# A change to a kernel

A Trainium2 kernel in raw Bass. Each change is traced through the code before it is run; then its result is given, and at the end why.

## The inputs

From the reference program:

~~~python
D_MODEL = 1024
BATCH = 1
SEQ = 1024
DEPTH = 1
MEM_LEN = 256
D_MIX = D_MODEL
SB_HEAD_DIM = 64
SB_WIDTH = D_MIX // 2
SB_HEADS = SB_WIDTH // SB_HEAD_DIM
POOL_WIDTH = D_MIX - SB_WIDTH
POOL_WINDOWS = (2, 4, 8, 16)
POOL_GROUPS = len(POOL_WINDOWS)
POOL_GROUP_DIM = POOL_WIDTH // POOL_GROUPS
IN_COLS = 3 * SB_WIDTH + POOL_WIDTH
Q_BLOCK = 128
MEM_HEADS = 4
MEM_HEAD_DIM = D_MODEL // MEM_HEADS
D_FF = 256 * ((8 * D_MODEL // 3 + 255) // 256)
FFN_RESIDUAL_WEIGHT = 0.5
EPS = 1e-6
kernel_name = "hybrid_stickbreaking_pool_macaron_layer"
_drawn_inputs = setup_inputs
def setup_inputs(seed: int = 0) -> dict:
    key = jax.random.key(seed)
    ks = jax.random.split(key, 24)
    def dense(k, shape, fan_in):
        return jax.random.normal(k, shape, jnp.float32) * fan_in ** -0.5
    def gain(k, shape):
        return 1.0 + 0.02 * jax.random.normal(k, shape, jnp.float32)
    L, D = DEPTH, D_MODEL
    return {
        "x": jax.random.normal(ks[0], (BATCH, SEQ, D), jnp.float32),
        "mem": jax.random.normal(ks[1], (BATCH, MEM_LEN, D), jnp.float32),
        "ffn1_norm": gain(ks[2], (L, D)),
        "ffn1_w_gate": dense(ks[3], (L, D, D_FF), D),
        "ffn1_w_up": dense(ks[4], (L, D, D_FF), D),
        "ffn1_w_down": dense(ks[5], (L, D_FF, D), D_FF),
        "mix_norm": gain(ks[6], (L, D)),
        "w_in": dense(ks[7], (L, D, IN_COLS), D),
        "w_pool": dense(ks[8], (L, POOL_GROUPS, POOL_GROUP_DIM, POOL_GROUP_DIM), POOL_GROUP_DIM),
        "pool_scale": gain(ks[9], (L, POOL_WIDTH)),
        "w_out": dense(ks[10], (L, D_MIX, D), D_MIX),
        "mem_q_norm": gain(ks[11], (L, D)),
        "mem_kv_norm": gain(ks[12], (L, D)),
        "mem_w_q": dense(ks[13], (L, D, D), D),
        "mem_w_kv": dense(ks[14], (L, D, 2 * D), D),
        "mem_w_o": dense(ks[15], (L, D, D), D),
        "ffn2_norm": gain(ks[16], (L, D)),
        "ffn2_w_gate": dense(ks[17], (L, D, D_FF), D),
        "ffn2_w_up": dense(ks[18], (L, D, D_FF), D),
        "ffn2_w_down": dense(ks[19], (L, D_FF, D), D_FF),
        "final_norm": gain(ks[20], (D,)),
    }
def setup_inputs(seed=0):
    import zlib
    import numpy as np
    out = dict(_drawn_inputs(seed))
    spreads = {}
    factors = {'ffn1_norm': 6.43,
     'mix_norm': 4.202,
     'pool_scale': 5.936,
     'mem_q_norm': 8.0,
     'mem_kv_norm': 8.0,
     'ffn2_norm': 22.798,
     'final_norm': 8.691}
    for name, (base, spread) in spreads.items():
        noise = np.random.default_rng([zlib.crc32(name.encode()), seed]).standard_normal(out[name].shape)
        drawn = base * np.exp(spread * noise) if base else spread * noise
        out[name] = __import__('jax').numpy.asarray(drawn.astype(out[name].dtype))
    for name, factor in factors.items():
        out[name] = (out[name] * factor).astype(out[name].dtype)
    return out
~~~

## The kernel

This version passes the check below. Parts that the changes do not touch are left out, as marked.

~~~python
from contextlib import ExitStack
import concourse.bass as bass
from concourse import mybir
ALU = mybir.AluOpType
ACT = mybir.ActivationFunctionType
F32 = mybir.dt.float32
F32R = mybir.dt.float32r
AX_X = mybir.AxisListType.X
P = 128
HALF = 512
EPS = 1e-6
POOL_WINDOWS = (2, 4, 8, 16)
PAD = max(POOL_WINDOWS)
def layer_program(nc, x, mem, ffn1_norm, ffn1_w_gate, ffn1_w_up, ffn1_w_down, mix_norm, w_in, w_pool,
                  pool_scale, w_out, mem_q_norm, mem_kv_norm, mem_w_q, mem_w_kv, mem_w_o,
                  ffn2_norm, ffn2_w_gate, ffn2_w_up, ffn2_w_down, final_norm, out):
    _, SEQ, D = x.shape
    MEM = mem.shape[1]
    F = ffn1_w_gate.shape[2]
    DC = D // P
    TC = SEQ // P
    HT = HALF // P
# ... lines 23 to 25 left out
    SBW = D // 2
    HEADS = SBW // 64
# ... lines 28 to 31 left out
    NG = len(POOL_WINDOWS)
# ... lines 33 to 37 left out
    with ctx:
        def sb(name, shape, dt=F32, into=ctx):
            return into.enter_context(nc.sbuf_tensor(name, shape, dt))
        def sem(name):
            return ctx.enter_context(nc.semaphore(name))
# ... lines 43 to 64 left out
        std = sb("std", [P, 8, HT])
# ... lines 66 to 83 left out
        silu, h_sum, gain_all, y_row, y_sq = (ffn_bufs[n] for n in ("silu", "h_sum", "gain_all", "y_row", "y_sq"))
# ... lines 85 to 117 left out
        q_stack, k_hi2, k_lo2 = r1["q_stack"], r1["k_hi2"], r1["k_lo2"]
# ... lines 119 to 126 left out
        stage_hi, stage_lo = r4["stage_hi"], r4["stage_lo"]
        beta, rest, aT_hi, aT_lo = r3["beta"], r4["rest"], r4["aT_hi"], r4["aT_lo"]
        mv_hi, mv_lo, prob, pT_hi, pT_lo = r4["mv_hi"], r4["mv_lo"], r4["prob"], r4["pT_hi"], r4["pT_lo"]
        mstat = sb("mstat", [P, 2, 4, HT])
        mvar = sb("mvar", [P, 8, MC])
        fstat = sb("fstat", [P, 8, TC])
        q_spill_hi = nc.dram_tensor("q_spill_hi", [SBW, SEQ], F32).ap()
        q_spill_lo = nc.dram_tensor("q_spill_lo", [SBW, SEQ], F32).ap()
        k_spill_hi = nc.dram_tensor("k_spill_hi", [SBW, SEQ], F32).ap()
        k_spill_lo = nc.dram_tensor("k_spill_lo", [SBW, SEQ], F32).ap()
        ps = ctx.enter_context(nc.psum_tensor("ps", [P, 8, HALF], F32))
        s_const, s_counts = sem("s_const"), sem("s_counts")
        s_rows_in = sem("s_rows_in")
        s_gains_ps, s_gains = sem("s_gains_ps"), sem("s_gains")
        s_x_in = [sem(f"s_x_in{t}") for t in range(TC)]
        s_row_sq = sem("s_row_sq")
        s_xt_ps = sem("s_xt_ps")
        s_xt, s_xt_a = sem("s_xt"), sem("s_xt_a")
        s_sq, s_ssq, s_tot, s_var, s_std = sem("s_sq"), sem("s_ssq"), sem("s_tot"), sem("s_var"), sem("s_std")
        s_chain, s_diag, s_bc = sem("s_chain"), sem("s_diag"), sem("s_bc")
        s_xn_tmp, s_xn_hi, s_xn = sem("s_xn_tmp"), sem("s_xn_hi"), sem("s_xn")
        class Ffn:
            def __init__(self, tag, gate, up, down, norm):
                self.gate, self.up, self.down = gate[0], up[0], down[0]
                self.norm = norm
                (self.gate_in, self.up_in, self.down_in,
# ... lines 153 to 156 left out
                 self.out_done, self.out_free) = (
                    sem(f"{tag}_{n}") for n in (
# ... lines 159 to 165 left out
        a_in = [sem("a_in0"), sem("a_in1")]
        a_hi, a_lo = sem("a_hi"), sem("a_lo")
        a_half = sem("a_half")
        a_out, a_ehi, a_free = sem("a_out"), sem("a_ehi"), sem("a_free")
        s_wsum, s_pooled, s_pads, s_pchain, s_dchain = (
            sem("s_wsum"), sem("s_pooled"), sem("s_pads"), sem("s_pchain"), sem("s_dchain"))
        s_wp_in, s_wp_hi, s_wp = sem("s_wp_in"), sem("s_wp_hi"), sem("s_wp")
        s_pl_hi, s_pl = sem("s_pl_hi"), sem("s_pl")
        s_spill = [sem("s_spill0"), sem("s_spill1")]
        s_stack = [sem("s_stack0"), sem("s_stack1")]
        s_z, s_sig, s_mask, s_scan = sem("s_z"), sem("s_sig"), sem("s_mask"), sem("s_scan")
        s_a, s_a_far = sem("s_a"), sem("s_a_far")
        s_aT_ps, s_aT_hi, s_aT = sem("s_aT_ps"), sem("s_aT_hi"), sem("s_aT")
        s_o, s_o_hi, s_o_free = sem("s_o"), sem("s_o_hi"), sem("s_o_free")
        b_in = [sem("b_in0"), sem("b_in1")]
        b_hi, b_lo = sem("b_hi"), sem("b_lo")
        b_half = sem("b_half")
        b_out, b_ehi, b_free = sem("b_out"), sem("b_ehi"), sem("b_free")
        s_mem_in, s_mem_sq, s_mem_chain, s_mem_scaled = (
            sem("s_mem_in"), sem("s_mem_sq"), sem("s_mem_chain"), sem("s_mem_scaled"))
        s_memT_ps, s_memT_tmp, s_memT_hi, s_memT = (
            sem("s_memT_ps"), sem("s_memT_tmp"), sem("s_memT_hi"), sem("s_memT"))
# ... lines 188 to 197 stand in the diff
            return slice(half * HALF, (half + 1) * HALF)
        def cols(w, n):
            return w[:, n * P:(n + 1) * P].rearrange("(c p) m -> p c m", p=P)
        def wide_cols(w, n):
            rows = slice((n % 2) * D // 2, (n % 2 + 1) * D // 2)
            return w[rows, (n // 2) * 2 * P:(n // 2 + 1) * 2 * P].rearrange("(e p) m -> p e m", p=P)
        def wide(buf, slot):
            return buf[:, slot].rearrange("p c m -> p (c m)").rearrange("p (e m) -> p e m", m=2 * P)
        def plain(ap):
            return ap.bitcast(F32)
        POOL_FIRST, POOL_AMONG = 4, ((0, 1), (1, 2), (2, 4))
        wi = w_in[0]
        A_TILES = [("q", 0), ("k", 0), ("u", 0), ("q", 1), ("u", 1), ("k", 1), ("u", 2), ("q", 2), ("u", 3),
                   ("k", 2), ("v", 0), ("v", 1), ("v", 2), ("v", 3), ("q", 3), ("k", 3)]
        a_column = {"q": 0, "k": SBW, "v": 2 * SBW, "u": 3 * SBW}
        a_units, a_work, a_empty, a_done, u_done = [], [("pair", 0, 0), ("pair", 1, 2)], [], [], []
        for half in range(2):
            for n in range(2):
                a_units.append((*A_TILES[n], half))
                a_empty.append(("unit", len(a_units) - 1))
                if half:
                    a_empty.append(("split", n + 2))
                    a_done.append(len(a_units))
        late = []
        for n, (kind, j) in enumerate(A_TILES):
# ... lines 223 to 225 left out
            if kind == "v":
                a_work.append(("wide", n, k))
                parts = range(TC) if j % 2 else ()
# ... lines 229 to 233 left out
            a_done.append(len(a_units) if parts else None)
            if n + 2 < len(A_TILES):
                a_empty.append(("split", n + 2))
            a_empty += late
            late = [("mean", j)] if kind == "u" else []
            if kind == "u":
                u_done.append(len(a_units))
        A_PROJ = len(a_units)
        a_units += [("pool", g, half) for g in range(NG) for half in range(2)]
        pool_first = range(A_PROJ, A_PROJ + POOL_FIRST)
        pool_among = [range(A_PROJ + POOL_FIRST + a, A_PROJ + POOL_FIRST + b) for a, b in POOL_AMONG]
        a_empty += [("unit", k) for k in pool_first]
        a_slot, slot = [], 0
        for kind, _, _ in a_units:
            a_slot.append(slot)
            slot = 1 - slot if kind in ("q", "k") else slot
        a_bank, a_after, a_hi_of, ring, holds = [], [], [], 0, {}
        for k, (kind, j, part) in enumerate(a_units):
            if kind == "v":
                bank = (part + 4) % TC
# ... lines 254 to 278 left out
            B_STEPS += [("S", 0, h)] + tiles("q1", HD * h, HD * h + 1) + [("T", 0, h)]
            B_STEPS += tiles("q1", HD * h + 1, HD * (h + 1)) + [("PV", 0, h)]
        for h in range(MHEADS):
            B_STEPS += [("S", 1, h)] + tiles("o0", HD * h, HD * h + 1) + [("T", 1, h)]
# ... lines 283 to 291 left out
        for step in B_STEPS:
# ... lines 293 to 302 left out
        def tail_steps(q):
            steps = [("hi", 0), ("hi", 1)]
            for k in range(2 * DC):
                steps.append(("add", k))
# ... lines 307 to 309 left out
                    steps += [("tot", q), ("var", q), ("diag", q)]
                if k == DC + 5:
                    steps.append(("bc", q))
                if k >= DC + 6:
# ... lines 314 to 319 stand in the diff
        for m in range(M):
            i = 2 * PAIR_ORDER[m % TC // 2] + m % 2
            turns_before.append(turns_before[-1] + i // 4 + 1)
        def tile_at(m):
            return m // TC, 2 * PAIR_ORDER[m % TC // 2] + m % 2
        def pair_at(w):
            return w // (TC // 2), PAIR_ORDER[w % (TC // 2)]
# ... lines 327 to 346 left out
        def _(sp):
            def x_load(t):
                sp.dma_start(x_rows[:, t, :], x[0, t * P:(t + 1) * P, :]).then_inc(s_x_in[t], 16)
            for t in range(HT):
                x_load(t)
            def ffn_loads(F_, between=None):
                def gate_up(c, first=False):
                    if not first:
                        sp.wait_ge(F_.gate_lo, c)
                    sp.dma_start(gate_raw[:], F_.gate[:, bass.ds(c * P, P)]
                                 .rearrange("(c p) m -> p c m", p=P)).then_inc(F_.gate_in, 16)
                    if not first:
                        sp.wait_ge(F_.up_lo, c)
                    sp.dma_start(up_raw[:], F_.up[:, bass.ds(c * P, P)]
                                 .rearrange("(c p) m -> p c m", p=P)).then_inc(F_.up_in, 16)
                def down(c, first=False):
                    if not first:
                        sp.wait_ge(F_.down_lo, c)
                    sp.dma_start(down_raw[:], F_.down[bass.ds(c * P, P), :]).then_inc(F_.down_in, 16)
# ... lines 366 to 371 left out
                with sp.Fori(0, FC - 3) as it:
                    gate_up(it + 3)
                    down(it + 1)
                sp.wait_ge(F_.gate_lo, FC)
                sp.dma_start(gate_raw[:].rearrange("p c m -> p (c m)"),
                             F_.down[(FC - 2) * P:(FC - 1) * P, :]).then_inc(F_.gate_in, 16)
                sp.wait_ge(F_.up_lo, FC)
# ... lines 379 to 384 stand in the diff
                    sp.wait_ge(f1.out_done, 2 * DC * GROUPS)
                    sp.dma_start(wp_raw[:], w_pool[0].rearrange("g p m -> p g m")).then_inc(s_wp_in, 16)
                for k, (kind, j, half) in enumerate(a_units[:A_PROJ]):
                    if n >= 4 and n != 5 and kind in ("q", "k") and (
                            k < 4 if n == 4 else A_TILES[n - 4] == (kind, j)):
                        to_hi, to_lo = (q_spill_hi, q_spill_lo) if kind == "q" else (k_spill_hi, k_spill_lo)
                        sp.wait_ge(a_free, k + 1)
                        slot = a_slot[k]
                        sp.dma_start(to_hi[j * P:(j + 1) * P, tok(half)],
                                     plain(stage_hi[:, slot])).then_inc(s_spill[slot], 16)
                        sp.dma_start(to_lo[j * P:(j + 1) * P, tok(half)],
                                     plain(stage_lo[:, slot])).then_inc(s_spill[slot], 16)
                if n < len(A_TILES):
                    kind, j = A_TILES[n]
                    if n >= 2:
                        sp.wait_ge(a_lo, n - 1)
                    if kind == "v":
                        src, to = wide_cols(wi[:, a_column["v"]:], j), wide(wa_raw, n % 2)
# ... lines 403 to 420 stand in the diff
                    sp.wait_ge(b_lo, n - 1)
                if kind == "mv":
                    sp.dma_start(wide(wb_raw, n % 2), wide_cols(mem_v, j)).then_inc(b_in[n % 2], 16)
                else:
                    sp.dma_start(wb_raw[:, n % 2], cols(b_source[kind], j)).then_inc(b_in[n % 2], 16)
                if n == 1:
                    sp.wait_ge(s_o, W)
                    for c in range(MC):
                        sp.dma_start(mem_rows[:, c, :], mem[0, c * P:(c + 1) * P, :]).then_inc(s_mem_in, 16)
            sp.wait_ge(s_S, 2 * MHEADS)
            sp.wait_ge(b_free, b_first[pv_step(2 * MHEADS - 1)] + HD)
            ffn_loads(f2)
            sp.wait_ge(b_out, n_units)
            sp.dma_start(gain_all[:], final_norm.rearrange("(a d) -> a d", a=1)
                         .broadcast_to([P, D])).then_inc(s_fin_in, 16)
            for t in range(TC):
                sp.wait_ge(s_y, t + 1)
                sp.dma_start(out[0, t * P:(t + 1) * P, :], y_row[:, t % 2, :]).then_inc(s_out[t % 2], 16)
            for slot in range(2):
                sp.wait_ge(s_out[slot], 16 * TC // 2)
        @block.gpsimd
        def _(pool):
# ... lines 443 to 449 left out
            for raw, hi, lo_, landed, split, done in (
                    (up_raw, up_hi, up_lo, f1.up_in, f1.up_hi, f1.up_lo),):
                pool.wait_ge(split, 1)
                pool.tensor_tensor(lo_[:], raw[:], plain(hi[:]), ALU.subtract).then_inc(done, 1)
            def sum_squares(q, c):
# ... lines 455 to 459 left out
                if c == 1:
                    if q >= 4:
                        pool.wait_ge(s_tot, q - 3)
                    pool.tensor_tensor(total, sq[:, 0], sq[:, 1], ALU.add).then_inc(s_ssq, 2)
                else:
                    pool.wait_ge(s_ssq, nth)
                    pool.tensor_tensor(total, total, sq[:, nth % 2], ALU.add).then_inc(s_ssq, 1)
# ... lines 467 to 474 left out
            for g, w in enumerate(POOL_WINDOWS):
# ... lines 476 to 479 left out
                while step < w:
                    dst = (s0, s1)[k % 2]
                    ins = pool.tensor_tensor(dst[:, PAD:], src[:, PAD:], src[:, PAD - step:PAD + SEQ - step],
                                             ALU.add)
# ... lines 484 to 513 left out
        def _(pe):
# ... lines 515 to 518 left out
            def norm_tot(q):
                pe.wait_ge(s_ssq, DC * (q - 1))
                half = q % 2
                for j in range(HT):
                    mm = pe.matmul(ps[:, half, 2 * j:2 * j + 2],
                                   ssq[:, half * HALF + j * P:half * HALF + (j + 1) * P],
                                   ones[:, 0:2], start=True, stop=True)
                mm.then_inc(s_tot, 1)
# ... lines 527 to 529 left out
            def pair(ways, ready, norm, together, between={}):
                def chunk(w, d):
                    to, hi, lo, done, half = ways[w]
                    mm = three(to, hi(d), lo(d), act_hi[:, d, tok(half)], act_lo[:, d, tok(half)],
                               d == 0, d == DC - 1)
                    if d == DC - 1:
                        mm.then_inc(done, 1)
# ... lines 537 to 550 left out
            def x_turn(t, c, bank, last):
                mm = pe.transpose(ps[:, bank, (t % HT) * P:(t % HT + 1) * P],
                                  x_rows[:, t, c * P:(c + 1) * P], ident[:])
                if last:
                    mm.then_inc(s_xt_ps, 1)
# ... lines 556 to 561 left out
            rows = GP + NG
            pe.transpose(ps[:, 0, 0:rows], gain_rows[:], ident[0:rows, 0:rows]).then_inc(s_gains_ps, 1)
            pe.wait_ge(s_xt_a, X_BY_ACT.index(BC_BANK[0]) + 1)
            norm_bc(0)
            def x_turns(lo_, hi_):
                for c in range(lo_, hi_):
# ... lines 568 to 570 left out
                    else:
                        pe.wait_ge(s_xt_a, HT + c - 3)
# ... lines 573 to 576 left out
            def ffn(F_, final):
                def product(c, which, half):
# ... lines 579 to 583 left out
                    for d in range(DC):
                        mm = three(ps[:, 2 * which + half, :], whi[:, d, :], wlo[:, d, :],
                                   act_hi[:, d, tok(half)], act_lo[:, d, tok(half)], d == 0, d == DC - 1)
                    mm.then_inc(done, 1)
# ... lines 588 to 591 left out
                def down(g, parity):
                    pe.wait_ge(F_.down_lo, 2 * g + 2)
                    pe.wait_ge(F_.h_lo, 4 * g + 4)
                    for k in range(2 * DC):
                        half, d = divmod(k, DC)
                        pe.wait_ge(F_.out_free, 2 * DC * g + k + 1)
                        for s in range(2):
                            blk = slice(d * P, (d + 1) * P)
                            mm = three(ps[:, 4 + k % 4, :], down_hi[:, s, blk], down_lo[:, s, blk],
                                       h_hi[:, 2 * parity + s, tok(half)], h_lo[:, 2 * parity + s, tok(half)],
                                       s == 0, s == 1)
                        mm.then_inc(F_.out_done, 1)
# ... lines 604 to 609 left out
                if F_.norm == 0:
# ... lines 611 to 616 left out
                    pe.wait_ge(s_xt_a, HT + 6)
# ... lines 618 to 630 left out
                def output(k):
                    half, d = divmod(k, DC)
                    pe.wait_ge(F_.out_free, LAST + k + 1)
                    for s, (whi, wlo) in enumerate(((gate_hi, gate_lo), (up_hi, up_lo))):
                        mm = three(ps[:, 4 + k % 4, :], whi[:, d, :], wlo[:, d, :],
                                   h_hi[:, s, tok(half)], h_lo[:, s, tok(half)], s == 0, s == 1)
                    mm.then_inc(F_.out_done, 1)
                if final:
# ... lines 639 to 642 left out
                    for t in range(HT, TC):
                        y_turn(t)
                else:
                    for step in tail_steps(2):
                        if step[0] == "add":
                            output(step[1])
                        elif step[0] == "tot":
                            norm_tot(step[1])
                        elif step[0] == "bc":
# ... lines 652 to 661 stand in the diff
            def a_emptied(k):
                if a_after[k]:
                    pe.wait_ge(a_free, a_after[k])
            for step in a_work:
                if step[0] == "pair":
                    _, half, k = step
                    pair([(ps[:, a_bank[k + n], :], lambda d, n=n: wa_hi[:, n, d, :],
                           lambda d, n=n: wa_lo[:, n, d, :], a_out, half) for n in range(2)],
                         [(a_lo, 1), (a_lo, 2)], 2 + half, DC if half == 0 else DC // 2,
                         {1: [lambda: norm_tot(3)], 6: [lambda: norm_bc(3)]} if half == 0 else {})
                elif step[0] == "unit":
# ... lines 673 to 675 left out
                    for d in range(DC):
                        mm = three(ps[:, a_bank[k], :], wa_hi[:, n % 2, d, :], wa_lo[:, n % 2, d, :],
                                   act_hi[:, d, tok(half)], act_lo[:, d, tok(half)], d == 0, d == DC - 1)
                    mm.then_inc(a_out, 1)
                else:
                    _, n, k = step
                    second = A_TILES[n][1] % 2
                    pe.wait_ge(a_lo, n + 1)
                    for t in range(TC):
                        if not second:
                            a_emptied(k + t)
                        for e in range(DC // 2):
                            d = DC // 2 * second + e
                            tt = slice(t * P, (t + 1) * P)
                            mm = three(ps[:, a_bank[k + t], 0:2 * P], act_hi[:, d, tt], act_lo[:, d, tt],
                                       wide(wa_hi, n % 2)[:, e], wide(wa_lo, n % 2)[:, e], d == 0, d == DC - 1)
                        if second:
                            mm.then_inc(a_out, 1)
                    if not second:
                        mm.then_inc(a_half, 1)
            pe.wait_ge(s_wp, 1)
            def pool_map(k):
                _, g, half = a_units[k]
                a_emptied(k)
                pe.wait_ge(s_pl, k - A_PROJ + 1)
                three(ps[:, a_bank[k], :], wp_hi[:, g, :], wp_lo[:, g, :],
                      pool_hi[:, half], pool_lo[:, half], True, True).then_inc(a_out, 1)
            for k in pool_first:
                pool_map(k)
            def scores(m):
                h, i = tile_at(m)
                if m % TC == 0:
                    pe.wait_ge(s_stack[h % 2], 96 * (h // 2 + 1))
# ... lines 709 to 711 left out
                for lo in range(0, n, HALF):
                    keys = slice(lo, min(n, lo + HALF))
                    z = ps[:, z_bank[m][0] + lo // HALF, 0:keys.stop - lo]
                    pe.matmul(z, q_stack[:, h % 2, i * P:(i + 1) * P], k_lo2[:, h % 2, keys],
                              start=True, stop=False)
                    mm = pe.matmul(z, q_stack[:, h % 2, i * P:(i + 1) * P], k_hi2[:, h % 2, keys],
                                   start=False, stop=True)
                mm.then_inc(s_z, 1)
            def turn(m):
# ... lines 721 to 723 left out
                for nth, bank, first, end in turns(m):
                    if nth >= 3:
                        pe.wait_ge(s_aT, nth - 2)
                    for j in range(first, end):
                        mm = pe.transpose(ps[:, bank, (j - first) * P:(j - first + 1) * P],
                                          beta[:, m % 4, j * P:(j + 1) * P], ident[:])
                    mm.then_inc(s_aT_ps, 1)
            def values(w):
# ... lines 732 to 737 left out
                for j in range(2 * b + 2):
                    lo = P if j == 2 * b + 1 else 0
                    block = AT_FIRST[b] + j
                    mm = three(o[:, lo:], v_hi[:, j, pair], v_lo[:, j, pair],
                               aT_hi[:, block, lo:], aT_lo[:, block, lo:], j == 0, j == 2 * b + 1)
                mm.then_inc(s_o, 1)
# ... lines 744 to 758 left out
            for step in B_STEPS:
                k = b_first[step]
                if step[0] == "tile":
# ... lines 762 to 770 left out
                    if kind == "mv":
                        for t in range(MC):
                            if j % 2 == 0:
                                pe.wait_ge(b_free, k + t - 3)
                            for e in range(DC // 2):
                                d = DC // 2 * (j % 2) + e
                                tt = slice(t * P, (t + 1) * P)
                                mm = three(ps[:, 4 + (k + t) % 4, 0:2 * P], memT_hi[:, d, tt], memT_lo[:, d, tt],
                                           wide(wb_hi, n % 2)[:, e], wide(wb_lo, n % 2)[:, e],
                                           d == 0, d == DC - 1)
                            if j % 2:
                                mm.then_inc(b_out, 1)
                        if j % 2 == 0:
                            mm.then_inc(b_half, 1)
# ... lines 785 to 789 left out
                    for d in order:
# ... lines 791 to 793 left out
                        if kind == "mk":
                            mm = three(bank[:, 0:MEM], wb_hi[:, n % 2, d, :], wb_lo[:, n % 2, d, :],
# ... lines 796 to 800 left out
                        mm = three(bank, wb_hi[:, n % 2, d, :], wb_lo[:, n % 2, d, :],
                                   act_hi[:, d, tok(half)], act_lo[:, d, tok(half)], *ends)
                    mm.then_inc(b_out, 1)
                elif step[0] == "memT":
                    pe.wait_ge(s_mem_scaled, MC)
                    for c in range(DC):
                        if c >= 4:
                            pe.wait_ge(s_memT_tmp, c - 3)
                        for t in range(MC):
                            mm = pe.transpose(ps[:, c % 4, t * P:(t + 1) * P],
                                              mem_rows[:, t, c * P:(c + 1) * P], ident[:])
                        mm.then_inc(s_memT_ps, 1)
# ... lines 813 to 818 left out
                elif step[0] == "S":
# ... lines 820 to 822 left out
                    if w >= 1:
                        pe.wait_ge(s_exp, HT * w)
                    for t in range(HT):
                        tt = slice(t * P, (t + 1) * P)
                        for e in range(HD):
                            c = HD * h + e
                            mm = three(ps[:, t // 2, (t % 2) * MEM:(t % 2 + 1) * MEM],
                                       mq_hi[:, c, tt], mq_lo[:, c, tt], mk_hi[:, c, :], mk_lo[:, c, :],
                                       e == 0, e == HD - 1)
                    mm.then_inc(s_S, 1)
                elif step[0] == "T":
# ... lines 834 to 838 left out
                    for m in range(MC):
                        for t in range(HT):
                            mm = pe.transpose(ps[:, 2 + m, t * P:(t + 1) * P],
                                              prob[:, w % 2, t, m * P:(m + 1) * P], ident[:])
                    mm.then_inc(s_pT_ps, 1)
                elif step[0] == "PV":
# ... lines 845 to 847 left out
                    for e in range(HD):
                        pe.wait_ge(b_free, k - 3)
                        ch = slice((HD * h + e) * P, (HD * h + e + 1) * P)
                        for m in range(MC):
                            mm = three(ps[:, 4 + k % 4, :], mv_hi[:, m, ch], mv_lo[:, m, ch],
                                       pT_hi[:, m, :], pT_lo[:, m, :], m == 0, m == MC - 1)
                        mm.then_inc(b_out, 1)
# ... lines 855 to 857 left out
        def _(act):
# ... lines 859 to 865 left out
            def norm_std(q):
                act.wait_ge(s_var, q + 1)
                act.activation(std[:, q, :], var[:, q, :], ACT.Sqrt).then_inc(s_std, 1)
# ... lines 869 to 914 left out
            for t in range(HT):
# ... lines 916 to 926 left out
            for c in range(DC):
                xn_hi(0, c)
                if c in (1, 3, 5, 6):
                    row_square(HT + (1, 3, 5, 6).index(c))
# ... lines 931 to 937 left out
            def a_weight(n):
                act.wait_ge(a_in[n % 2], 16 * (n // 2 + 1))
                if n >= 2:
                    if a_done[n - 2] is None:
                        act.wait_ge(a_half, A_TILES[n - 2][1] // 2 + 1)
                    else:
                        act.wait_ge(a_out, a_done[n - 2])
                copy(wa_hi[:, n % 2], wa_raw[:, n % 2]).then_inc(a_hi, 1)
            ffn(f1)
            for step in tail_steps(2):
                if step[0] == "add":
# ... lines 949 to 957 left out
            def pool_hi_part(k):
                g, half = divmod(k, 2)
                act.wait_ge(s_pooled, g + 1)
                if k >= 2:
                    act.wait_ge(a_out, A_PROJ + k - 1)
                copy(pool_hi[:, half], pooled[:, g, tok(half)]).then_inc(s_pl_hi, 1)
            spills = [0, 0]
            def empty(step):
# ... lines 966 to 969 left out
                    a_weight(step[1])
                if step[0] != "unit":
                    return
# ... lines 973 to 979 stand in the diff
                    act.wait_ge(a_out, k + 1)
                if kind == "pool":
                    copy(act_hi[:, DC // 2 + j, tok(part)], bank,
                         scale=gains[:, GP + j:GP + j + 1]).then_inc(a_ehi, 1)
                    if k - A_PROJ + 2 < 2 * NG:
                        pool_hi_part(k - A_PROJ + 2)
                elif kind == "v":
                    copy(v_hi[:, part, (j - 1) * P:(j + 1) * P], bank[:, 0:2 * P]).then_inc(a_ehi, 1)
                elif kind in ("q", "k"):
                    slot = a_slot[k]
                    if spills[slot]:
                        act.wait_ge(s_spill[slot], 32 * spills[slot])
                    copy(stage_hi[:, slot], bank).then_inc(a_ehi, 1)
                    spills[slot] += 1
# ... lines 994 to 1009 left out
            for s in range(M + VALUE_LAG):
                if s < M:
                    n = (tile_at(s)[1] + 1) * P
                    act.wait_ge(s_z, s + 1)
                    z = ps[:, slice(*z_bank[s]), :].rearrange("p b n -> p (b n)")[:, 0:n]
# ... lines 1015 to 1021 left out
                    if s >= 4:
                        act.wait_ge(s_aT_ps, turns_before[s - 3])
                    act.activation(beta[:, s % 4, 0:n], z, ACT.Sigmoid, scale=SB_SCALE).then_inc(s_sig, 1)
                if s < TURN_LAG:
                    for k in pool_among[s]:
                        empty(("unit", k))
                m = s - TURN_LAG
                if 0 <= m < M:
                    for nth, bank, first, end in turns(m):
                        act.wait_ge(s_aT_ps, nth + 1)
                        if m % 2 == 0 and first == 0 and m >= 4:
                            act.wait_ge(s_o, m // 2 - 1)
                        copy(aT_part(aT_hi, m, first, end),
                             ps[:, bank, 0:(end - first) * P].rearrange("p (j t) -> p j t", t=P)
                             ).then_inc(s_aT_hi, 1)
                if s >= VALUE_LAG and (s - VALUE_LAG) % 2 == 0:
                    w = (s - VALUE_LAG) // 2
                    h, b = pair_at(w)
                    rows = slice(64 * (h % 2), 64 * (h % 2 + 1))
                    act.wait_ge(s_o, w + 1)
                    copy(act_hi[rows, h // 2, b * 2 * P:(b + 1) * 2 * P],
                         ps[rows, 7, (w % 2) * 2 * P:(w % 2 + 1) * 2 * P]).then_inc(s_o_hi, 1)
# ... lines 1044 to 1046 left out
            for step in B_STEPS:
# ... lines 1048 to 1085 left out
                elif step[0] == "S":
                    w = step[1] * MHEADS + step[2]
                    act.wait_ge(s_nmx, w + 1)
                    for t in range(HT):
# ... lines 1090 to 1103 left out
                        act.wait_ge(b_out, k + e + 1)
                        copy(act_hi[:, HD * h + e, tok(half)], ps[:, 4 + (k + e) % 4, :]).then_inc(b_ehi, 1)
            for c in range(DC):
                if c == 0:
# ... lines 1108 to 1121 stand in the diff
                return dve.tensor_tensor(to, value, plain(hi), ALU.subtract)
            def newton(ms, root, cols_, chain, base):
                r, t, t2, y = cols_
                dve.reciprocal(r, root).then_inc(chain, 1)
# ... lines 1126 to 1130 left out
                dve.tensor_scalar(t, t2, -0.5, 1.5, ALU.mult, ALU.add).then_inc(chain, 1)
# ... lines 1132 to 1134 left out
            def norm_var(q):
                if q < 2:
                    dve.wait_ge(s_row_sq, HT * (q + 1) + 1)
                    src = x_sq[:, HT * q:HT * (q + 1)]
                else:
                    dve.wait_ge(s_tot, q - 1)
                    src = ps[:, q % 2, 0:2 * HT:2]
                dve.tensor_scalar(var[:, q, :], src, 1.0 / D, EPS, ALU.mult, ALU.add).then_inc(s_var, 1)
            def norm_diag(q):
                dve.wait_ge(s_std, q + 1)
                newton(var[:, q, :], std[:, q, :], [rstd[:, q, i, :] for i in range(4)], s_chain, 5 * q)
                if q:
                    dve.wait_ge(s_bc, q)
                for j in range(HT):
# ... lines 1149 to 1154 left out
            def xn(q, c):
# ... lines 1156 to 1160 left out
                if q < 2:
                    if q == 0 and c in X_BY_ACT:
                        dve.wait_ge(s_xt_a, X_BY_ACT.index(c) + 1)
                    elif q == 1:
                        dve.wait_ge(s_xt_a, HT + c + 1)
# ... lines 1166 to 1179 left out
            def add(F_, before, k):
                half, d = divmod(k, DC)
                dve.wait_ge(F_.out_done, before + k + 1)
                dve.scalar_tensor_tensor(out=xT[:, d, tok(half)], in0=ps[:, 4 + k % 4, :], scalar=0.5,
                                         in1=xT[:, d, tok(half)], op0=ALU.mult,
                                         op1=ALU.add).then_inc(F_.out_free, 1)
            def ffn(F_):
# ... lines 1187 to 1207 left out
                with dve.Fori(0, (GROUPS - 1) // 2) as it:
                    for parity in (1, 0):
                        g = 2 * it + (1 if parity else 2)
                        chunk(2 * g, parity, 0)
                        chunk(2 * g + 1, parity, 1)
# ... lines 1213 to 1231 stand in the diff
                dve.wait_ge(s_xt_ps, c + 1)
                dve.tensor_copy(xT[:, c, tok(0)], ps[:, c, :]).then_inc(s_xt, 1)
            norm_var(0)
# ... lines 1235 to 1253 left out
            for step in tail_steps(2):
                if step[0] == "add":
                    add(f1, LAST, step[1])
# ... lines 1257 to 1269 left out
            def empty(step):
# ... lines 1271 to 1273 left out
                if step[0] == "split":
                    a_weight(step[1])
                elif step[0] == "unit":
# ... lines 1277 to 1283 stand in the diff
                        dve.wait_ge(a_out, k + 1)
                        if j:
                            dve.wait_ge(s_pooled, j)
                        dve.tensor_copy(u[:, PAD + part * HALF:PAD + (part + 1) * HALF], bank
# ... lines 1288 to 1290 left out
                    if kind == "pool":
                        to = act_lo[:, DC // 2 + j, tok(part)]
                        dve.scalar_tensor_tensor(out=to, in0=bank, scalar=gains[:, GP + j:GP + j + 1],
                                                 in1=plain(act_hi[:, DC // 2 + j, tok(part)]), op0=ALU.mult,
                                                 op1=ALU.subtract).then_inc(a_free, 1)
                        if k - A_PROJ + 2 < 2 * NG:
                            pool_lo_part(k - A_PROJ + 2)
                    elif kind == "v":
                        c256 = slice((j - 1) * P, (j + 1) * P)
                        lo(v_lo[:, part, c256], bank[:, 0:2 * P], v_hi[:, part, c256]).then_inc(a_free, 1)
                    elif kind in ("q", "k"):
                        slot = a_slot[k]
                        if spills[slot]:
                            dve.wait_ge(s_spill[slot], 32 * spills[slot])
                        lo(stage_lo[:, slot], bank, stage_hi[:, slot]).then_inc(a_free, 1)
                        spills[slot] += 1
# ... lines 1307 to 1341 left out
            for s in range(M + VALUE_LAG):
                if 0 <= s - STICK_LAG < M:
                    stick(s - STICK_LAG)
                if s < TURN_LAG:
                    for k in pool_among[s]:
                        empty(("unit", k))
                m = s - TURN_LAG
                if 0 <= m < M:
                    for nth, bank, first, end in turns(m):
                        dve.wait_ge(s_aT_hi, nth + 1)
                        lo(aT_part(aT_lo, m, first, end),
                           ps[:, bank, 0:(end - first) * P].rearrange("p (j t) -> p j t", t=P),
                           aT_part(aT_hi, m, first, end)).then_inc(s_aT, 1)
                if s >= VALUE_LAG and (s - VALUE_LAG) % 2 == 0:
                    w = (s - VALUE_LAG) // 2
                    h, b = pair_at(w)
                    at = (slice(64 * (h % 2), 64 * (h % 2 + 1)), h // 2, slice(b * 2 * P, (b + 1) * 2 * P))
# ... lines 1359 to 1364 left out
            for step in B_STEPS:
                k = b_first[step]
                if step[0] == "tile":
                    _, kind, j = step
                    if kind in ADDS:
                        half = int(kind[-1])
                        dve.wait_ge(b_out, k + 1)
                        dve.tensor_tensor(xT[:, j, tok(half)], ps[:, 4 + k % 4, :], xT[:, j, tok(half)],
                                          ALU.add).then_inc(b_free, 1)
# ... lines 1374 to 1376 left out
                    elif kind == "mv" and j % 2:
                        for t in range(MC):
                            c256 = slice((j - 1) * P, (j + 1) * P)
# ... lines 1380 to 1387 left out
                elif step[0] == "mem_rms":
                    dve.wait_ge(s_mem_sq, MC)
                    dve.tensor_scalar(mvar[:, 1, :], mvar[:, 0, :], 1.0 / D, EPS, ALU.mult,
                                      ALU.add).then_inc(s_mem_chain, 1)
# ... lines 1392 to 1416 left out
                elif step[0] == "S":
# ... lines 1418 to 1424 left out
                    dve.wait_ge(s_exp, HT * (w + 1))
                    dve.reciprocal(st[:, 3, :], st[:, 2, :]).then_inc(s_rinv, 1)
                    dve.wait_ge(s_rinv, w + 1)
                    for t in range(HT):
# ... lines 1429 to 1446 left out
                xn(7, c)
            ffn(f2)
            dve.wait_ge(f2.out_free, BANKS + LAST)
# ... lines 1450 to 1458 stand in the diff
def kernel(**inputs):
    import numpy as np
    from concourse import bacc
# ... lines 1462 to 1473 left out
~~~

## The check

Each version is built for the chip and then run in the instruction-level simulator with its race detector on. The run must end, and the outputs must be finite and agree with the reference within bounds. A version can fail by a data race, a semaphore race, a deadlock, NaN or inf, wrong values, a read of memory that it has not written, or a refusal by the build. The simulator fills memory that was never written with NaN and refuses most reads of bytes that still belong to an earlier tile.

## Change 1, to the kernel above

~~~diff
--- before.py
+++ after.py
@@ -188,10 +188,11 @@
         s_S, s_mx, s_nmx, s_exp, s_rinv, s_prob = (
             sem("s_S"), sem("s_mx"), sem("s_nmx"), sem("s_exp"), sem("s_rinv"), sem("s_prob"))
         s_pT_ps, s_pT_hi, s_pT = sem("s_pT_ps"), sem("s_pT_hi"), sem("s_pT")
-        s_fin_in, s_yT, s_ysq, s_fchain, s_fstd, s_y = (
-            sem("s_fin_in"), sem("s_yT"), sem("s_ysq"), sem("s_fchain"), sem("s_fstd"), sem("s_y"))
+        s_fin_in, s_yT, s_ysq, s_fvar, s_fchain, s_fstd, s_y = (
+            sem("s_fin_in"), sem("s_yT"), sem("s_ysq"), sem("s_fvar"), sem("s_fchain"), sem("s_fstd"), sem("s_y"))
         s_out = [sem("s_out0"), sem("s_out1")]
         XN3_FIRST = 1
+        Y_BANK = (0, 2, 0, 2, 4, 6, 0, 2)
         BC_BANK = (6, 7, 2, 3, 2, 3, 2, 6)
         X_BY_ACT, X_BANKS = (6, 7, 4, 5), (1, 3, 4, 5)
         def tok(half):
@@ -314,6 +315,10 @@
                     steps.append(("xn", q, k - DC - 6))
             return steps + [("xn", q, i) for i in range(DC - 6, 5)] + [("var", q + 1), ("xn", q, 5), ("diag", q + 1),
                             ("xn", q, 6), ("xn", q, 7)]
+        Y_STEPS = [(step, t) for t in range(HT) for step in ("mean", "std", "rows")]
+        Y_STEPS += [("mean", HT)]
+        for t in range(HT, TC):
+            Y_STEPS += [("mean", t + 1)] * (t + 1 < TC) + [("std", t), ("rows", t)]
         M = HEADS * TC
         W = M // 2
         turns_before = [0]
@@ -379,6 +384,19 @@
                 sp.dma_start(up_raw[:].rearrange("p c m -> p (c m)"),
                              F_.down[(FC - 1) * P:, :]).then_inc(F_.up_in, 16)
             ffn_loads(f1, between=lambda: [x_load(t) for t in range(HT, TC)])
+            def stack_load(h):
+                if h < 2:
+                    sp.wait_ge(a_out, a_done[h - 2])
+                else:
+                    sp.wait_ge(s_z, TC * (h - 1))
+                if h in (0, HEADS - 2):
+                    for slot in range(2):
+                        sp.wait_ge(s_spill[slot], 32 * (2 * SBW // P - (2 if h == 0 else 0)))
+                rows = slice(64 * h, 64 * (h + 1))
+                for to, lower, upper in ((q_stack, q_spill_hi, q_spill_lo), (k_hi2, k_spill_hi, k_spill_hi),
+                                         (k_lo2, k_spill_lo, k_spill_lo)):
+                    sp.dma_start(plain(to[0:64, h % 2]), lower[rows, :]).then_inc(s_stack[h % 2], 16)
+                    sp.dma_start(plain(to[64:P, h % 2]), upper[rows, :]).then_inc(s_stack[h % 2], 16)
             sp.wait_ge(f1.h_lo, 2 * FC)
             for n in range(len(A_TILES) + 4):
                 if n == 4:
@@ -403,18 +421,10 @@
                     else:
                         src, to = cols(wi, a_column[kind] // P + j), wa_raw[:, n % 2]
                     sp.dma_start(to, src).then_inc(a_in[n % 2], 16)
-            sp.wait_ge(a_out, A_PROJ)
-            for h in range(HEADS):
-                if h >= 2:
-                    sp.wait_ge(s_z, TC * (h - 1))
-                if h in (0, HEADS - 2):
-                    for slot in range(2):
-                        sp.wait_ge(s_spill[slot], 32 * (2 * SBW // P - (2 if h == 0 else 0)))
-                rows = slice(64 * h, 64 * (h + 1))
-                for to, lower, upper in ((q_stack, q_spill_hi, q_spill_lo), (k_hi2, k_spill_hi, k_spill_hi),
-                                         (k_lo2, k_spill_lo, k_spill_lo)):
-                    sp.dma_start(plain(to[0:64, h % 2]), lower[rows, :]).then_inc(s_stack[h % 2], 16)
-                    sp.dma_start(plain(to[64:P, h % 2]), upper[rows, :]).then_inc(s_stack[h % 2], 16)
+                if n == len(A_TILES) + 2:
+                    stack_load(0)
+            for h in range(1, HEADS):
+                stack_load(h)
             sp.wait_ge(s_z, M)
             for n, (_, kind, j) in enumerate(B_TILES):
                 if n >= 2:
@@ -652,10 +662,10 @@
                             norm_bc(step[1])
             def y_turn(t):
                 pe.wait_ge(f2.out_free, BANKS + LAST + DC * (t // HT + 1))
-                if t >= 2:
-                    pe.wait_ge(s_y, t - 1)
+                if t in (2, 3, 6, 7):
+                    pe.wait_ge(s_y, t - 1 if t < HT else t - 3)
                 for c in range(DC):
-                    mm = pe.transpose(ps[:, 2 * (t % 2) + c // 4, (c % 4) * P:(c % 4 + 1) * P],
+                    mm = pe.transpose(ps[:, Y_BANK[t] + c // 4, (c % 4) * P:(c % 4 + 1) * P],
                                       xT[:, c, t * P:(t + 1) * P], ident[:])
                 mm.then_inc(s_yT, 1)
             ffn(f1, final=False)
@@ -973,7 +983,7 @@
                 k = step[1]
                 kind, j, part = a_units[k]
                 bank = ps[:, a_bank[k], :]
-                if k == A_PROJ:
+                if k == A_PROJ - 2:
                     pool_hi_part(0)
                     pool_hi_part(1)
                 if kind != "u":
@@ -1108,14 +1118,20 @@
                     norm_std(7)
                 xn_hi(7, c)
             ffn(f2)
-            for t in range(TC):
+            def row_mean(t):
                 act.wait_ge(s_yT, t + 1)
                 if t:
                     act.wait_ge(s_ysq, t)
-                act.activation(y_sq[:], ps[:, 2 * (t % 2):2 * (t % 2) + 2, :].rearrange("p b n -> p (b n)"),
+                act.activation(y_sq[:], ps[:, Y_BANK[t]:Y_BANK[t] + 2, :].rearrange("p b n -> p (b n)"),
                                ACT.Square, accum_out=fstat[:, 0, t:t + 1]).then_inc(s_ysq, 1)
-                act.wait_ge(s_fchain, 6 * t + 1)
+            def row_std(t):
+                act.wait_ge(s_fvar, t + 1)
                 act.activation(fstat[:, 2, t:t + 1], fstat[:, 1, t:t + 1], ACT.Sqrt).then_inc(s_fstd, 1)
+            for step, t in Y_STEPS:
+                if step == "mean":
+                    row_mean(t)
+                elif step == "std":
+                    row_std(t)
         @block.vector
         def _(dve):
             def lo(to, value, hi):
@@ -1213,19 +1229,20 @@
                         dve.wait_ge(F_.out_free, BANKS + 2 * DC * (g - 1))
                         for k in range(2 * DC):
                             add(F_, 2 * DC * (g - 1), k)
-            def final_rows(t):
+            def row_var(t):
                 dve.wait_ge(s_ysq, t + 1)
                 dve.tensor_scalar(fstat[:, 1, t:t + 1], fstat[:, 0, t:t + 1], 1.0 / D, EPS, ALU.mult,
-                                  ALU.add).then_inc(s_fchain, 1)
+                                  ALU.add).then_inc(s_fvar, 1)
+            def final_rows(t):
                 dve.wait_ge(s_fstd, t + 1)
                 newton(fstat[:, 1, t:t + 1], fstat[:, 2, t:t + 1], [fstat[:, i, t:t + 1] for i in (3, 4, 5, 6)],
-                       s_fchain, 6 * t + 1)
+                       s_fchain, 5 * t)
                 if t == 0:
                     dve.wait_ge(s_fin_in, 16)
                 if t >= 2:
                     dve.wait_ge(s_out[t % 2], 16 * (t // 2))
                 dve.scalar_tensor_tensor(out=y_row[:, t % 2, :],
-                                         in0=ps[:, 2 * (t % 2):2 * (t % 2) + 2, :].rearrange("p b n -> p (b n)"),
+                                         in0=ps[:, Y_BANK[t]:Y_BANK[t] + 2, :].rearrange("p b n -> p (b n)"),
                                          scalar=fstat[:, 6, t:t + 1], in1=gain_all[:], op0=ALU.mult,
                                          op1=ALU.mult).then_inc(s_y, 1)
             def x_copy(c):
@@ -1277,7 +1294,7 @@
                     k = step[1]
                     kind, j, part = a_units[k]
                     bank = ps[:, a_bank[k], :]
-                    if k == A_PROJ:
+                    if k == A_PROJ - 2:
                         pool_lo_part(0)
                         pool_lo_part(1)
                     if kind == "u":
@@ -1450,9 +1467,13 @@
             for k in range(2 * DC):
                 add(f2, LAST, k)
                 if k >= DC + 1 and k % 2:
+                    row_var((k - DC) // 2)
                     final_rows((k - DC) // 2)
-            for t in range(HT, TC):
-                final_rows(t)
+            for step, t in Y_STEPS:
+                if t >= HT and step == "mean":
+                    row_var(t)
+                elif t >= HT and step == "rows":
+                    final_rows(t)
 _INS = ["x", "mem", "ffn1_norm", "ffn1_w_gate", "ffn1_w_up", "ffn1_w_down", "mix_norm", "w_in", "w_pool",
         "pool_scale", "w_out", "mem_q_norm", "mem_kv_norm", "mem_w_q", "mem_w_kv", "mem_w_o",
         "ffn2_norm", "ffn2_w_gate", "ffn2_w_up", "ffn2_w_down", "final_norm"]
~~~

### Trace

1. The diff in order.
 - Semaphore `s_fvar` and the table `Y_BANK = (0, 2, 0, 2, 4, 6, 0, 2)` are added, and so is the list `Y_STEPS`.
 - SP: the stack loads (`q_stack`, `k_hi2`, `k_lo2`) become `stack_load(h)`. Head 0 now loads inside the tile loop, and the single wait on `a_out` is split.
 - PE: `y_turn` takes banks from `Y_BANK` and waits on `s_y` only for t in 2, 3, 6, 7.
 - ACT: `pool_hi_part(0)` and `(1)` move to k == A_PROJ - 2. The final loop splits into `row_mean` and `row_std`.
 - DVE: `row_var` is split out of `final_rows`, the Newton base becomes 5*t, the `pool_lo_part` calls move to A_PROJ - 2, and the tail follows `Y_STEPS`.

2. `stack_load(0)`: which wait replaces `sp.wait_ge(a_out, A_PROJ)`? It is `a_out >= a_done[h - 2]`, so `a_done[-2]`. `a_done` is indexed by tile, as ACT's `a_done[n - 2]` shows. Sixteen tiles make index -2 tile 14 (q3) and -1 tile 15 (k3). k3 has two units, one per half, so the counts are A_PROJ - 2 and A_PROJ. Each unit adds one on PE, and the Trainium skill's TensorE page states that matmuls complete in program order. At A_PROJ - 2, therefore, every read of weight slot 14 % 2 = 0 is over, while tile 15 may still use slot 1. Head 0 writes stack slot 0 and head 1 writes slot 1 after A_PROJ.

3. Does stack slot 0 share bytes with weight slot 1? The overlay of `r1` is left out. From the views, each weight buffer is [P, 2, 8, 128], 4 KiB a slot, and a stack buffer over SEQ = 1024 keys is also 4 KiB a slot. A slot-for-slot overlay would be safe: raw slot 0 was read by the ACT and DVE splits, PE waited on `a_lo` before its matmuls, and `a_out` carries that order. Nothing printed contradicts it, but the layout itself is unseen.

4. Are the spilled rows for head 0 in DRAM at n == 18? At n == 4 the units k < 4 go out (q0, k0); n = 5 is skipped; n = 6 to 18 send A_TILES[2] to A_TILES[14]. Through n = 18 that is q0, k0, q1, k1, q2, k2, q3, or 14 units, 7 per slot, 224 increments per slot. The wait is 32 * (8 - 2) = 192, already issued, so SP does not wait on a DMA it has yet to issue. Head 0 reads rows 0 to 63, from q0 and k0.

5. Could 192 be met by the seventh spill of a slot while the sixth is in flight? ACT waits `s_spill[slot] >= 32 * spills[slot]`, 192 for the seventh unit, before refilling the stage. SP issues the seventh only after `a_free`, so 192 was complete by then. The mixing of increments is closed. Head 6 waits for 256, and k3 was spilled at n = 19 before `stack_load(1)`, so all eight are issued.

6. Does the early load stall the loop? At n = 18 SP needs A_PROJ - 2 units on PE. Tile 15 was loaded at n = 15, and q3's spills are issued earlier in the same trip. ACT's k3 copies need 224 per slot, which those spills supply. Then n = 19 waits on `a_free` for k3, which needs nothing further from SP. No cycle. For h = 2 to 7, the wait `s_z >= TC * (h - 1)` protects each slot from the previous head as before.

7. Pool parts at A_PROJ - 2. `pool_hi_part(0)` waits `s_pooled >= 1` and both parts read `pooled[:, 0, ...]`. Before tile u3 was emptied, DVE had waited `s_pooled >= 3`, so group 0 existed long before. `pool_lo_part` is moved to the same index, and ACT issues its parts before emptying that unit, so DVE's partner needs nothing DVE has not done. The ordering lost is ACT's earlier `a_out >= A_PROJ`; it would matter only if `pool_hi` or `pool_lo` shared bytes with operands of the last two units. That allocation is left out, and the printed lines show no such sharing. PE's `pool_map` still waits on `s_pl`.

8. `y_turn` banks, by hand. t = 0: banks 0, 1. t = 1: 2, 3. t = 2: 0, 1 after `s_y >= 1`. t = 3: 2, 3 after `s_y >= 2`. t = 4: 4, 5 with no `s_y` wait. t = 5: 6, 7 with none. t = 6: 0, 1 after `s_y >= 3`, covering t = 2. t = 7: 2, 3 after `s_y >= 4`, covering t = 3. An `s_y` follows `s_ysq` and `s_fstd`, so it covers the ACT square as well as the DVE row.

9. Do t = 4 and 5 hit banks 4 to 7 while the last adds read them? For t >= HT, PE waits `f2.out_free >= BANKS + LAST + 2 * DC`, which the last `add(f2, LAST, 15)` on bank 7 completes. That closes it; the removed `s_y` waits only guarded banks 0 to 3.

10. Can ACT and DVE meet in one bank? The PSUM page of the Trainium skill forbids even two reads there. While DVE forms row t, ACT squares at most t + 1: pairs (3,4) use 2 and 4, (4,5) 4 and 6, (5,6) 6 and 0, (6,7) 0 and 2. For the same t, DVE's row follows `s_fstd`, hence the square. For t + 2, ACT first runs `row_std(t + 1)`, which may run while row t is still read: for t = 4, mean 6 is issued before std 5, after std 4. It reads bank 0, while row 4 reads bank 4 and row 5 bank 6. Mean 7 reads bank 2 while rows 5 and 6 use 6 and 0. All disjoint.

11. Order of the tail. DVE runs var 4, var 5, rows 4, var 6, rows 5, var 7, rows 6, rows 7. Var 6 needs the square of t = 6, hence `s_y >= 3`; var 7 needs `s_y >= 4`. Both are given by rows 0 to 3, run after adds k = 9, 11, 13, 15. ACT's std 4 needs `s_fvar` 5, which DVE posts before waiting on mean 5. No loop of waits.

12. Counts. A Newton adds five, as `norm_diag` with base 5*q shows; the sixth increment was the variance, now on `s_fvar`. Base 5*t therefore matches. `row_std` waits `s_fvar >= t + 1`; Newton's read of `fstat[:, 1, t]` follows through `s_fstd`. Columns differ by t, so var t + 1 does not touch Newton's t. `y_sq` reuse keeps `s_ysq >= t`, and `y_row` keeps `s_out`.

13. Weighing: the printed semaphore counts and banks all close. The riskiest access is the write of stack slot 0 while tile 15 is still multiplying, held by `sp.wait_ge(a_out, a_done[h - 2])` with its slot parity; the unseen overlays of `r1` and `pool_hi` are the remaining doubt. The forecast is a pass.

Verdict before the run: it passes the check (chance of passing: 80 in 100).

### Result

The version failed with a data race.

~~~text
RaceCondition: Single-core race (core 0)
WRITE(aT_lo) without proper synchronization with prior op READ(stage_lo) that updates s_spill0 to 256, but this WRITE only waited on s_spill0 >= 224. The prior op is SDMA packets on HWDGE queue of SP (qSPDynamicHW) engines 0,1,2,3,4,5,6,7,8,9,10,11,12,13,14,15 (#126 on engine 0).
Prior Instruction I-188 :  SP DMACopy out=[dt.float32@k_spill_lo_set+393216:[[1024, 128], [1, 512]]] in=[dt.float32@stage_lo_set:[[1024, 128], [1, 512]]] queue=qSPDynamicHW mode=Copy oob_is_err=True cce_op=AluOpType.bypass single_packet=False ant_dge_precooked=True  update:S[s_spill0]+=16
Current Instruction I-10834 : DVE TensorTensor wait:S[s_aT_hi]>=1 out=[dt.float32r@aT_lo_set+2048:[[3072, 128], [1, 128]]] in=[dt.float32@ps_set+2048:[[4096, 128], [1, 128]], dt.float32@aT_hi_set+2048:[[3072, 128], [1, 128]]] op=AluOpType.subtract  update:S[s_aT]++1
~~~

## Trying a fix

The message sets the `aT_lo` write, DVE I-10834, against I-188, SP's spill of `stage_lo` to `k_spill_lo` row 384: k3, half 0, the eighth unit of slot 0, taking `s_spill0` from 224 to 256. DVE and ACT wait only 224 before refilling a stage. Formerly head 0's stack DMA followed every spill on SP's rings, and a later packet's write comes after an earlier one's read, so `s_stack[0] >= 96` on PE covered the spill. `if n == len(A_TILES) + 2: stack_load(0)` issues it at n = 18, but k3 spills at n = 19. A repair must put both slots' last spills before the reuse. PE before the first score also covers `aT_hi`; waiting in `stack_load(0)` would precede the issue and hang.

~~~diff
--- before.py
+++ after.py
@@ -717,4 +717,7 @@
                 if m % TC == 0:
                     pe.wait_ge(s_stack[h % 2], 96 * (h // 2 + 1))
+                    if m == 0:
+                        for slot in range(2):
+                            pe.wait_ge(s_spill[slot], 32 * (2 * SBW // P))
                 if z_free_after[m]:
                     pe.wait_ge(s_sig, 2 * z_free_after[m])
~~~

Each slot receives eight units of 32, so 256 is the final count and no increment stays uncounted. `s_z` then carries the order to ACT and DVE, for `stage_hi` and `stage_lo` alike. SP issues the k3 spills before `stack_load(1)`, and they need no score, so no cycle arises. The risk left is a fault hidden later, in the new tail or an unseen overlay. Chance of passing: 86 in 100.

The patched version passed the check.

The run confirms that the final-count wait on PE closes the reported race and that the rest of the change passes; it was not run on a chip. It cures the fault and keeps head 0's early load, giving up any overlap of the first scores with the last spills. "taking `s_spill0` from 224 to 256" fits the unit's two DMAs; the `stage_lo` DMA alone adds 16, from 240.

## Why change 1 failed

The deciding rule is the one on the Trainium skill's DMA page: on one engine's queue, a later descriptor's completion shows that earlier ones have finished reading. Both transfers have 128 or 64 outer rows, so that page's rule gives all 16 engines. In the changed version the `aT_lo` write is ordered neither after the full completion count of the k3 spill nor after a DMA issued behind it, so a chip could spill overwritten k3 data; not run there.

The trace in hindsight. No step followed the `stage` buffers to their next owner. Step 5 noted that "k3 was spilled" at n = 19, which is after head 0's load, but relied on "Head 6 waits for 256" and did not ask who writes the stage bytes earlier. Step 6 tested the early load only for a stall. Step 3 examined `r1` alone, and step 13 took the write of stack slot 0 for the riskiest access and named `r1` and `pool_hi` as the doubts. Its statement that the semaphore counts "all close" was false: before the reuse by `aT_lo` only 224 of the 256 on `s_spill0` had been waited for.

The printed lines `stage_hi, stage_lo = r4["stage_hi"], r4["stage_lo"]` and `beta, rest, aT_hi, aT_lo = r3["beta"], r4["rest"], r4["aT_hi"], r4["aT_lo"]` put both pairs in one region. That the bytes overlap is not printed; the message shows it for `stage_lo` and `aT_lo`.

Step 2 listed what replaced the `a_out` wait, not what the later issue of the loads had guaranteed about earlier DMAs. Step 10 also misorders ACT: from t = 3 on, mean t + 2 comes before `row_std(t + 1)`, though its bank result stands.

To carry over. When a DMA is moved ahead of others on its queue, check which later buffer reuses relied on its completion to show that those earlier DMAs had finished reading, especially where regions are overlaid and the last transfers have no wait of their own.
